# A change to a kernel

A Trainium2 kernel in raw Bass. Each change is traced through the code before it is run; then its result is given, and at the end why.

## The inputs

From the reference program:

~~~python
D_MODEL = 1024
BATCH = 1
SEQ = 512
DEPTH = 2
HEAD_DIM = 64
N_A_LAYERS = DEPTH // 2
N_B_LAYERS = DEPTH - N_A_LAYERS
MAIN_W = (3 * D_MODEL) // 4
DIFF_HEADS = MAIN_W // (2 * HEAD_DIM)
DIFF_W = DIFF_HEADS * 2 * HEAD_DIM
SB_HEADS = MAIN_W // HEAD_DIM
SB_W = SB_HEADS * HEAD_DIM
MEM_HEADS = 4
MEM_LEN = 256
MEM_W = D_MODEL - MAIN_W
MEM_HEAD_DIM = MEM_W // MEM_HEADS
MIX_W = DIFF_W + MEM_W
A_IN = 3 * DIFF_W + MEM_W + MIX_W
B_IN = SB_W + MEM_W + MIX_W
ROPE_DIM = HEAD_DIM // 4
ROPE_THETA = 500000.0
BLOCK = 128
EPS = 1e-6
CHUNK = 64
GM_WIDTH = 1024
GM_GROUPS = 4
GM_BLOCK = 128
MLA_HEADS = 8
MLA_NOPE = 128
MLA_ROPE = 64
MLA_VDIM = 128
MLA_QK_DIM = MLA_NOPE + MLA_ROPE
MLA_Q_RANK = 384
MLA_KV_RANK = 256
MLA_WIDTH = MLA_HEADS * MLA_VDIM
ROPE_THETA_2 = 10000.0
Q_BLOCK = 128
LRU_WIDTH = 1280
LRU_BLOCKS = 16
LRU_BW = LRU_WIDTH // LRU_BLOCKS
LRU_C = 8.0
CONV_W = 4
N_IN = sum(IN_SIZES)
_drawn_inputs = setup_inputs
def setup_inputs(seed=0):
    out = dict(first_inputs(seed))
    for name, value in second_inputs(seed + 1).items():
        if name != "x":
            out[name + "_2"] = value
    return out
def setup_inputs(seed=0):
    import zlib
    import numpy as np
    out = dict(_drawn_inputs(seed))
    spreads = {}
    factors = {'a_q_norm': 4.754,
     'a_k_norm': 4.111,
     'a_lambda_q1': 3.3,
     'a_lambda_k2': 8.0,
     'a_subln': 3.773,
     'kv_norm': 5.679,
     'b_norm': 5.498,
     'mem_norm': 8.0,
     'mem_q_norm': 8.0,
     'mem_k_norm': 8.0,
     'gm_ln_g_2': 40.288,
     'gm_ln_b_2': 42.424,
     'gm_bs_2': 36.8,
     'mla_q_norm_g_2': 23.371,
     'mla_kv_norm_g_2': 22.996,
     'lru_b_a_2': 64.0,
     'lru_b_x_2': 64.0,
     'post_norm_g_2': 23.032,
     'lru_conv_w_2': 4.9,
     'lru_conv_b_2': 8.0,
     'lru_w_a_2': 8.0,
     'lru_w_x_2': 8.0,
     'lru_lambda_2': 8.0,
     'w_proj_c_2': 4.444}
    for name, (base, spread) in spreads.items():
        noise = np.random.default_rng([zlib.crc32(name.encode()), seed]).standard_normal(out[name].shape)
        drawn = base * np.exp(spread * noise) if base else spread * noise
        out[name] = __import__('jax').numpy.asarray(drawn.astype(out[name].dtype))
    for name, factor in factors.items():
        out[name] = (out[name] * factor).astype(out[name].dtype)
    return out
~~~

## The kernel

This version passes the check below. Parts that the changes do not touch are left out, as marked.

~~~python
import math
import numpy as np
import concourse.bass as bass
from concourse import mybir
FP32 = mybir.dt.float32
FP32R = mybir.dt.float32r
INT32 = mybir.dt.int32
BF16 = mybir.dt.bfloat16
ACT = mybir.ActivationFunctionType
ALU = mybir.AluOpType
AX_X = mybir.AxisListType.X
P = 128
# ... lines 13 to 23 left out
LH = 8
# ... lines 25 to 52 left out
def branch_out(s, blocks):
    out, at = [], 0
    for d in range(KT):
        out.append(f"{s}.merge{d}")
        while at * 8 < blocks * (d + 1):
            out.append(f"{s}.proj{at}")
            at += 1
    return out
def layer_stream():
    out = names("ckv", KVR) + names("cq", QR) + ["kr", "zb0", "zb1"] + names("uv", 2) + names("up", 4)
    out += ["zb2", "up4", "up5", "zb3", "up6", "up7"] + names("zb", LH)[4:]
# ... lines 64 to 68 left out
    out += names("xc", LT) + names("lg", 4) + names("c.merge", KT) + names("zc", LT) + names("c.proj", LT)
# ... lines 70 to 72 left out
def beside_latent():
    gate = lambda t: [(2, None)] * 3 + [(2, ("zb", t))]
    pair = lambda p: [(3, ("q", 2 * p)), (3, ("q", 2 * p + 1)), (2, ("k", 2 * p)), (2, ("k", 2 * p + 1))]
    return gate(2) + pair(2) + gate(3) + pair(3) + gate(4) + gate(5) + gate(6) + gate(7)
BESIDE_LATENT = beside_latent()
# ... lines 78 to 102 left out
        if kind not in self.sems:
# ... lines 104 to 112 left out
    def after(self, *key):
        if not self.rehearsed:
            return self.sem("rehearsal"), 1
        kind, count = self.rehearsed[key, self.section]
        return self.sem(kind), count
class Part:
    COUNTED = frozenset("job read sq sq_used sums sums_used std ln_var half_var_used std_used raw raw_used nrm nrm_used "
                        "turned turned_used gate gate_used score score_used max exp beta rest_of prob ptp pt unit mix "
# ... lines 121 to 127 left out
    def after(self, *key):
        return self.signals.after(*self.named(key))
def build(nc, stream, x_in, mem_in, pos_in, const_in, tables_in, first_in, layer_in, rows_in, ws_in, out, plans):
# ... lines 131 to 183 left out
    qk = [[place("qk0", at_0 + 8704, [P, SEQ]), place("qk1", at_0 + 9216, [P, SEQ]), place("qk2", at_y + 9728, [P, SEQ]),
# ... lines 185 to 200 left out
    proj = [bank("proj0"), bank("proj1")]
    stat, turned = bank("stat"), bank("turned")
    score = [bank("score0"), bank("score1")]
    ptp, mix = bank("ptp"), bank("mix")
    apart = (score + proj, [ptp, turned])
    beside = (score + [turned, proj[1]], [ptp, ptp])
# ... lines 207 to 237 left out
    def token_bank(j, b):
        return proj[j % 2] if b < 2 else score[b - 2]
    def lru_bank(j, n):
        return token_bank(j, n % 8) if n % 8 < 4 else [ptp, mix, turned, stat][n - 4]
    def sum_bank(d):
        return (score + [ptp, mix, turned])[d][:, :]
    def c_gate(d):
        return xpad[:, d // 2, d % 2 * SEQ:d % 2 * SEQ + SEQ] if d < 4 else (gate if d < 6 else std)[:, d % 2, :]
    def tiles_of(kind):
        return {"diff": [[u] for u in range(DH)], "stick": [[2 * t, 2 * t + 1] for t in range(MT)],
                "mem": [[2 * t, 2 * t + 1] for t in range(2)], "mla": [[2 * t, 2 * t + 1] for t in range(LH // 2)]}[kind]
# ... lines 249 to 251 left out
    class Bases:
        def __init__(self, C, kinds):
            n = {w: C.n[w] for w in ("step", "map", "unit", "tile")}
            self.step, self.map, self.unit, self.tile = {}, {}, {}, {}
            for kind in kinds:
                for w, at in (("step", self.step), ("map", self.map), ("unit", self.unit), ("tile", self.tile)):
                    at[kind] = n[w]
                n["step"] += len(steps_of(kind))
                n["map"] += maps(kind) * len(steps_of(kind))
# ... lines 261 to 267 left out
    def run(kinds, ahead, now, after, begin=None, at=0):
# ... lines 269 to 286 left out
    def qn(hd):
        return qk[hd // 2 % 2][hd % 2]
    def kn(hd):
        return qk[hd // 2 % 2][2 + hd % 2]
    def b_gate(t):
        return yf2[:, t, :] if t < 6 else qk[0][t - 6][:, :]
    def pt_home(kind, u):
        n = u % (2 if kind == "diff" else 3)
        if kind == "mla":
# ... lines 296 to 309 left out
    def mix_of(kind, t, e):
        return stat if kind == "mla" and e or kind == "mem" and t else mix
# ... lines 312 to 316 left out
    def gate_units(kind, z):
        if kind == "mla":
            return sum(n for n, _ in BESIDE_LATENT[:z + 1])
# ... lines 320 to 324 left out
    def gate_done(kind, z):
        if kind == "mla":
            return BESIDE_LATENT[z][1]
        done = gate_units(kind, z) // 8
        return done - 1 if done > (gate_units(kind, z - 1) // 8 if z else 0) else None
    class Counts:
        def __init__(self):
            self.n = dict.fromkeys(("job", "sq", "norm", "turn", "head", "step", "map", "unit", "tile", "gate"), 0)
        def next(self, what):
            self.n[what] += 1
            return self.n[what] - 1
# ... lines 336 to 363 left out
    def pe_program(pe):
# ... lines 365 to 383 left out
        def hold(S, j, b):
            at = j % 2 if b < 2 else b
            if at in last_at:
                pe.wait_ge(*S.after("read", last_at[at]))
# ... lines 388 to 400 left out
        def job_units(S, C, W, pairs, cols=SEQ, at=None, n=0):
            j = C.next("job")
            at = (j % 2 if n < 2 else n) if at is None else at
            bank_ = proj[at] if at < 2 else lru_bank(j, n)
            if at in last_at:
                pe.wait_ge(*S.after("read", last_at[at]))
            last_at[at] = j
            for i, (name, lhsT, rhs, key) in enumerate(pairs):
# ... lines 409 to 411 left out
                begun, ins = products(bank_[:, 0:cols], lhsT, rhs, i == 0, i == len(pairs) - 1)
# ... lines 413 to 418 left out
        def job(S, C, W, pairs, cols=SEQ, n=0):
# ... lines 420 to 427 left out
        def full(S, C, W, name, src, key, cols=SEQ, release_=True):
# ... lines 429 to 433 left out
        def tokens(S, C, W, slots, src, key, width, blocks, first_tile=0, reads=False, places=None):
            j0 = C.n["job"]
            per = SLOT // width
            for n, name in enumerate(slots):
                s = W.slot(name)
                W.need(name)
                for b in range(blocks):
                    if n == 0 and places:
                        pe.wait_ge(*S.after("read", last_at.get(places[b], j0 - 1)))
# ... lines 443 to 460 left out
        def group(S, C, W, slots, src, key, joins=(0, 0, 0, 0)):
# ... lines 462 to 498 left out
        def squares(S, C, weights, n, cols=SEQ, between=None):
# ... lines 500 to 528 left out
        def heads(S, C, W, jobs, rotate, cols=SEQ, together=None, between=None):
# ... lines 530 to 560 left out
        def attention(S, C, parts, after=(), gates=None, begin=None, part=None):
# ... lines 562 to 564 left out
            b0 = C.n["map"]
            if C.n["turn"]:
                pe.wait_ge(*S.after("turned_used", C.n["turn"] - 1))
            def scores(kind, z, t, e, i):
                if e:
                    return
                if kind == "mla" and i == 0:
                    pe.wait_ge(*S.after("qk", t))
                n, opened = keys(kind, i), []
                for h in range(len(tiles_of(kind)[t])):
                    for m in range(maps(kind)):
                        b = C.next("map")
                        if b - b0 >= 4:
                            pe.wait_ge(*S.after("score_used", b - 4))
                        elif b - b0 == 3:
                            pe.wait_ge(*S.after("read", last_at[1]))
                        opened.append((b, *parts[kind][0](t, h, i, m, n)))
                for y_ in range(len(opened[0][1])):
                    for b, ops, mask in opened:
                        ins = mm(scores4[b % 4][:, 0:n], *ops[y_], y_ == 0, y_ == len(ops) - 1 and mask is None)
                        if mask is None:
                            ins.then_inc(*S.mark("scored", ("score", b)))
                for b, _, mask in opened:
                    if mask is not None:
                        mm(scores4[b % 4][:, n - P:n], mask_of("ident"), mask, False, True)\
                            .then_inc(*S.mark("scored", ("score", b)))
            def now(previous, kind, z, t, e, i):
                s = C.next("step")
                pe.wait_ge(*S.after("prob", s))
                at_bank, bank_ = copied_from(part, kind, z, s)
# ... lines 595 to 600 left out
                src = prob2[:, s % 4, :] if kind == "mla" else prob1[:, 2 * (s % 4) + (kind == "stick"), :]
                for kb in range(keys(kind, i) // P):
                    ins = nc.tensor.transpose(bank_[:, kb * P:kb * P + P], src[:, kb * P:kb * P + P],
# ... lines 604 to 609 left out
                if gates:
                    for _ in range(gate_units(kind, z) - (gate_units(kind, z - 1) if z else 0)):
                        next(gates)
            late = []
            def mixing():
# ... lines 615 to 617 left out
                width = P if kind in ("diff", "mla") else HD
# ... lines 619 to 624 left out
                for kb in range(nk):
                    q0 = 0 if kind == "mem" else kb * P
                    for e in heads_:
                        u = at.unit[kind] + unit_of(kind, t, e)
                        o = mix_of(kind, t, e)[0 if kind == "mla" else HD * e:P if width == P else HD * e + HD, q0:SEQ]
# ... lines 630 to 638 left out
            pe.wait_ge(*S.after("score_used", C.n["map"] - 1))
        S, C = first, Counts()
# ... lines 641 to 657 left out
        for l, s in enumerate("ab"):
# ... lines 659 to 689 left out
            gates = gate_jobs(S, C, W, names(s + ".gate", KT))
# ... lines 691 to 716 left out
            if s == "a":
                attention(S, C, {"diff": (diff_ops, lambda t, e, kb: v1[:, kb, t * P:t * P + P]), "mem": mem_part},
                          [(lambda kind, t: squares(S, C, c("ones"), 1), 2, "diff")], gates, memory_values, part=s)
            else:
                attention(S, C, {"stick": (stick_ops, lambda t, e, kb: v1[:, kb, t * P + HD * e:t * P + HD * e + HD]),
                                 "mem": mem_part}, gates=gates, begin=last_queries, part=s)
            for _ in range(2):
                next(gates)
# ... lines 725 to 740 left out
        for l in range(LAYERS):
# ... lines 742 to 782 left out
            for t in range(LH // 2):
# ... lines 784 to 787 left out
            for e in range(2):
                up(12 + QR * e, QR, 0)
                turn(S, C, c("swap_b"), n0 + LH // 2 - 2 + e)
            for e in range(2):
                up(18 + KVR * e, KVR, QR)
            def second_pair():
# ... lines 794 to 797 left out
                pe.wait_ge(*S.after("read", last_at[4]))
            def beside_units():
                for _, item in BESIDE_LATENT:
                    if item is None:
                        continue
                    what, t = item
                    if what == "zb":
                        s = W.slot(f"zb{t}")
                        yield from job_units(S, C, W, [(f"zb{t}", s(k * P, k * P + P), both(h, k, 0, SEQ), None)
                                                       for k in range(KT)], at=0)
                        W.finish(f"zb{t}")
                    elif what == "q":
# ... lines 810 to 815 left out
            def mla_ops(t, e, i, m, n):
                hd, lo = 2 * t + e, HD * e
                return [(qn(hd)[:, i * P:i * P + P], kn(hd)[:, 0:n]),
                        (qr[lo:lo + HD, t, i * P:i * P + P], kr[lo:lo + HD, 0:n])], mask_of("chunk")
            pe.wait_ge(*S.after("sums_used", C.n["norm"] - 1))
            attention(S, C, {"mla": (mla_ops, lambda t, e, kb: v2[:, kb, (2 * t + e) * P:(2 * t + e) * P + P])},
                      gates=beside_units(), begin=second_pair)
            def out_and_merge(s, blocks):
                for d in range(KT):
                    full(S, C, W, f"{s}.merge{d}", h, None, release_=False)
                    pairs = []
                    for k in range(blocks):
                        n = blocks * d + k
                        w = W.slot(f"{s}.proj{n // 8}")
                        pairs.append((f"{s}.proj{n // 8}", w(n % 8 * P, n % 8 * P + P), both(y, k, 0, SEQ),
                                      ("y", s, k) if d == 0 else None))
                    job(S, C, W, pairs)
                    after = [f"{s}.proj{blocks * (d + 1) // 8}", f"{s}.merge{d + 1}"] if d < KT - 1 else []
                    W.finish_at(min([W.at[n] for n in after] or [W.at[f"{s}.proj{blocks - 1}"] + 1]))
# ... lines 835 to 838 left out
            def mixed_tokens(d):
# ... lines 840 to 843 left out
                for n in range(TB):
                    if d == 0:
                        pe.wait_ge(*S.after("gv", n))
                    ins = mm(score[d % 2][:, n * P:n * P + P], gv[:, n, d * P:d * P + P], ws[:, d // 2, :], n == 0, n == TB - 1)
# ... lines 848 to 857 left out
            def lru_gates(half):
# ... lines 859 to 867 left out
                for g in range(2):
# ... lines 869 to 881 left out
                    for term, (u, v) in enumerate(TERMS):
                        for k, (j, bank_) in enumerate(jobs):
                            rows_ = slice(32 * k, 32 * k + 32)
                            ins = mm(bank_, w[u][rows_, :], y[rows_, t0 + 4, v, :], False, term == 2)
# ... lines 886 to 889 left out
                def across(pairs, start, stop):
                    for n, (g, k) in pairs:
                        w = block(12 + n)
                        for term, (u, v) in enumerate(TERMS):
                            for low in range(2):
                                rows_ = slice(HD * low, HD * low + HD)
                                j, bank_ = jobs[(g + low) % 2]
                                last = stop and (n, term) == (pairs[-1][0], 2)
                                ins = mm(bank_, w[u][rows_, :], y[rows_, t0 + k + low, v, :],
# ... lines 899 to 909 left out
                for g, (j, bank_) in enumerate(jobs):
                    products(bank_, block(10 + g), both(y, t0 + 4, 0, SEQ), False, False)
# ... lines 912 to 922 left out
            for d in range(KT):
                pairs = []
                for k in range(LT):
                    n = LT * d + k
                    w = W.slot(f"c.proj{n // 8}")
                    pairs.append((f"c.proj{n // 8}", w(n % 8 * P, n % 8 * P + P), both(y, k, 0, SEQ),
# ... lines 929 to 931 left out
            for at in range(4, 8):
                pe.wait_ge(*S.after("read", last_at.pop(at)))
# ... lines 934 to 939 left out
            for at in (2, 3):
                pe.wait_ge(*S.after("read", last_at.pop(at)))
# ... lines 942 to 946 left out
    def act_program(act):
# ... lines 948 to 961 left out
        def next_job(S, C, later=False):
            j = C.next("job")
            wanted[0] = plans.get(("released", j + 1 if later == "gate" else j), 0) + RING
            if not later:
                feed(wanted[0])
            return j
# ... lines 968 to 972 left out
        def squares(S, C, srcs, scale, cols=SEQ, jobs=False, tag=None, between=lambda i: None, behind=lambda i: None):
            if jobs:
                tables()
                next_job(S, C)
                plans["squares_at", tag] = C.n["sq"]
            for i, (src, key) in enumerate(srcs):
                if jobs and i + 1 < len(srcs):
                    between(i + 1)
                    next_job(S, C, i + 1 == len(srcs) - 1)
# ... lines 982 to 991 left out
        def root(S, C, scale, cols=SEQ, half=0, alone=False, eps=True):
            root_begun(S, C, scale, cols, half, alone, eps)
            root_ended(S, C, cols)
        def root_begun(S, C, scale, cols=SEQ, half=0, alone=False, eps=True):
# ... lines 996 to 1007 left out
        def root_ended(S, C, cols=SEQ, square=None):
# ... lines 1009 to 1015 left out
        def heads(S, C, n, cols=SEQ, together=False, between=None):
            for i in range(n + 1):
                if i < n:
                    j, k, t = next_job(S, C), C.next("head"), C.next("sq")
                    bank_ = token_bank(j, i if together and i < 4 else 0)
# ... lines 1021 to 1023 left out
                    nc.scalar.activation(raw[:, k % 2, 0:cols], bank_[:, 0:cols], ACT.Copy)\
# ... lines 1025 to 1027 left out
                    nc.scalar.activation(sq[:, t % 2, 0:cols], bank_[:, 0:cols], ACT.Square)\
                        .then_inc(*S.mark("squared", ("sq", t), ("read", j)))
# ... lines 1030 to 1033 left out
        def take(S, C, dst, func=ACT.Copy, cols=SEQ, keys_=(), waits=(), block=0, bank_=None, used=True, later=False, **more):
            j = next_job(S, C, later)
            if func != ACT.Copy:
                loaded[0] = None
            act.wait_ge(*S.after("job", j))
            for key in waits:
                act.wait_ge(*S.after(*key))
            src = token_bank(j, block) if bank_ is None else bank_
            nc.scalar.activation(dst, src[:, 0:cols], func, **more)\
                .then_inc(*S.mark("taken", *([("read", j)] if used else []), *keys_))
        def take_gate(S, C, func, block=0):
            g = C.next("gate")
            take(S, C, gate[:, g % 2, :], func, keys_=[("gate", g)], block=block,
                 waits=[("gate_used", g - 2)] if g >= 2 else [])
        def attention(S, C, kinds, after=(), gates=None, begin=None, behind=lambda: None, part=None):
            scores4 = beside[0]
            at = Bases(C, kinds)
            def prob(kind, s, m):
                return prob2[:, s % 4, :] if kind == "mla" else prob1[:, 2 * (s % 4) + m, :]
# ... lines 1053 to 1055 left out
            def breaks(kind, z, t, e, i):
                s, b, n = at.step[kind] + z, at.map[kind] + z, keys(kind, i)
                free(s)
                act.wait_ge(*S.after("score", b))
# ... lines 1060 to 1063 left out
            def exps(kind, z, t, e, i):
# ... lines 1065 to 1067 left out
                for m in range(maps(kind)):
                    b = at.map[kind] + z * maps(kind) + m
                    act.wait_ge(*S.after("max", b))
                    nc.scalar.activation(prob(kind, s, m)[:, 0:n], scores4[b % 4][:, 0:n], ACT.Exp,
                                         bias=small[:, 16 + b % 4:17 + b % 4],
                                         scale=(P + HD) ** -0.5 if kind == "mla" else HD ** -0.5,
                                         accum_out=small[:, 20 + b % 4:21 + b % 4])\
                        .then_inc(*S.mark("exps", ("exp", b), ("score_used", b)))
            def now(previous, kind, z, t, e, i):
                if gates and previous and gate_done(*previous[0:2]) is not None:
                    gates(previous[0], gate_done(*previous[0:2]))
# ... lines 1079 to 1086 left out
                dst = pt_blocks(kind, u, i, nk)
                nc.scalar.activation(dst, copied_from(part, kind, z, s)[1][:, 0:nk * P].rearrange("p (k q) -> p k q", k=nk), ACT.Copy)\
# ... lines 1089 to 1094 left out
            if kinds[0] in ("stick", "mla"):
# ... lines 1096 to 1098 left out
            C.n["unit"], C.n["map"] = at.end["unit"], at.end["map"]
        S, C = first, Counts()
        act.wait_ge(consts_loaded, 16 * N_CONSTS)
        act.wait_ge(*S.after("eps"))
        def memory_key(i):
            k = C.next("head")
            take(S, C, raw[:, k % 2, 0:MEM], cols=MEM, keys_=[("raw", k)], waits=[("raw_used", k - 2)])
# ... lines 1106 to 1110 left out
        def memory_values(l, banks):
            for b in range(2):
                take(S, C, vm[:, l, b, :], cols=MEM, keys_=[("vm", l, b)], block=b, bank_=banks and banks[b])
# ... lines 1114 to 1130 left out
        for l, s in enumerate("ab"):
# ... lines 1132 to 1139 left out
            else:
# ... lines 1141 to 1143 left out
                for b in range(2):
                    take(S, C, vm[:, 1, b, :], cols=MEM, keys_=[("vm", 1, b)], block=b, later=True)
                feed(wanted[0])
                root(S, C, 1.0 / HD, MEM, half=0)
                for t in range(MT):
                    take(S, C, k1[:, t, :], block=t if t < 4 else 0, later=t >= 4)
# ... lines 1150 to 1152 left out
            for a, z in ((0, 512), (512, 768)) if s == "a" else ((512, 768), (0, 512)):
                for b in range(TB):
                    take(S, C, v1[:, b, a:z], cols=z - a, keys_=[("values_ready", s)], block=b, later=s == "b" and z - a == 256)
# ... lines 1156 to 1161 left out
            else:
                heads(S, C, 2, between=lambda: take(S, C, q1[:, 0, :], keys_=[("qk_ready", s)]))
                for t in range(1, MT - 1):
                    take(S, C, q1[:, t, :], keys_=[("qk_ready", s)])
# ... lines 1166 to 1172 left out
            def raw_gate(kind, t):
                t = MT + t if kind == "mem" else t
                take(S, C, yf1[:, t, :], keys_=[("raw_gate", s, t)], bank_=proj[0], later="gate")
            def sigmoid_gate(kind, t):
                if kind == "mem":
                    return raw_gate(kind, t)
                take(S, C, yf1[:, t, :], ACT.Sigmoid, keys_=[("sigmoid", s, t)], bank_=proj[0], used=False, later="gate" if t < MT - 1 else True)
# ... lines 1180 to 1183 left out
            def last_queries():
                take(S, C, q1[:, MT - 1, :], bank_=proj[0], keys_=[("q_last", s)])
            if s == "a":
                tables()
                attention(S, C, ["diff", "mem"], [(mix_square, 1, "diff"), (lambda kind, t: root_begun(S, C, 1.0 / P), 2, "diff"),
                                                  (lambda kind, t: root_ended(S, C, square=yf1[:, KT - 1, :]), 3, "diff")],
                          raw_gate, begin=lambda: memory_values(0, (proj[0], mix)), part=s)
                silu(0)
            else:
                loaded[0] = None
                attention(S, C, ["stick", "mem"], gates=sigmoid_gate, begin=last_queries, part=s)
            loaded[0] = None
            take(S, C, yf1[:, KT - 1, :], ACT.Silu, keys_=[("silu", s, KT - 1)], bank_=proj[0], later=True)
            for t in range(1 if s == "a" else MT, MT + 1):
                silu(t)
            if s == "a":
                act.wait_ge(*S.after("unit", C.n["unit"] - 1))
                act.dma_start(memraw[:, :, :], mem_in).then_inc(mem_loaded, 16)
            squares(S, C, [(x[:, k, :], ("x", s, k)) for k in range(KT)], 1.0 / DM, jobs=True, tag=(first.part, s),
                    between=lambda i: memory_key(0) if s == "a" and i == 6 else None,
                    behind=lambda i: unscaled_upper(i) if s == "b" else None)
        act.dma_start(rot[:, :, :], tables_in).then_inc(cols_loaded, 16)
        for l in range(LAYERS):
            S, loaded[0] = layers[l], None
            tables()
            for n in range(QR + KVR):
                k = QR + n if n < KVR else n - KVR
                j = next_job(S, C)
                bank_ = token_bank(j, n if l and n < 4 else 0)
                act.wait_ge(*S.after("job", j))
                nc.scalar.activation(craw[:, k, :], bank_[:, :], ACT.Copy)\
                    .then_inc(*S.mark("raw_copied", ("craw", k)))
                nc.scalar.activation(latent_sq[:, n, :], bank_[:, :], ACT.Square)\
                    .then_inc(*S.mark("squared", ("latent_sq", n), ("read", j)))
            head0 = C.n["head"]
            def take_head():
                k = C.next("head")
                take(S, C, nrm[:, k % 2, :], keys_=[("nrm", k)], waits=[("nrm_used", k - 2)] if k >= head0 + 2 else [])
            if l:
                root(S, C, 1.0 / (P * KVR), alone=True)
            if l:
                take_head()
            else:
                next_job(S, C)
                C.next("head")
            if l == 0:
                root(S, C, 1.0 / (P * KVR), alone=True, eps=False)
                take(S, C, b_gate(0), keys_=[("b_raw", 0)])
            root(S, C, 1.0 / (P * QR), alone=True, eps=l > 0)
            if l == 0:
                loaded[0] = None
                act.wait_ge(*S.after("b_raw", 0))
                nc.scalar.activation(b_gate(0), b_gate(0), ACT.Silu).then_inc(*S.mark("taken", ("silu", "b", 0)))
            for t in range(1 if l == 0 else 0, 2):
                take(S, C, b_gate(t), ACT.Silu, keys_=[("silu", "b", t)])
            for g in range(2):
                for b in range(TB):
                    take(S, C, v2[:, b, g * 512:g * 512 + 512], keys_=[("values_ready",)], block=b)
            for t in range(LH // 2):
                take_head()
            for hd in range(2):
                take(S, C, qn(hd)[:, :])
            for hd in range(2):
                take(S, C, kn(hd)[:, :], keys_=[("qk", 0)])
            def second_pair():
                take(S, C, qn(2)[:, :], bank_=ptp)
# ... lines 1250 to 1256 stand in the diff
                    loaded[0] = None
                    act.wait_ge(*S.after("b_raw", t))
                    for k in (t - 1, t):
                        nc.scalar.activation(b_gate(k), b_gate(k), ACT.Silu).then_inc(*S.mark("taken", ("silu", "b", k)))
# ... lines 1261 to 1279 stand in the diff
            def out_and_merge():
                for d in range(KT):
                    take_gate(S, C, ACT.Sigmoid)
                    next_job(S, C)
            act.wait_ge(*S.after("unit", C.n["unit"] - 1))
            act.wait_ge(*S.after("mix_used", 2 * MT + 4 + (LH // 2) * (l + 1) - 1))
            if l < LAYERS - 1:
                act.dma_start(rot[:, :, :], tables_in).then_inc(cols_loaded, 16)
            act.dma_start(rows[:, :, :], rows_in[l, :, :, :]).then_inc(rows_loaded, 16)
            act.dma_start(ws[:, :, :], ws_in[l, :, 0:4, :]).then_inc(rows_loaded, 16)
            act.dma_start(bs[:, :], ws_in[l, :, 4:8, :].rearrange("p a n -> p (a n)")).then_inc(rows_loaded, 16)
            out_and_merge()
            for g in range(2):
                for b in range(TB):
                    take(S, C, gv[:, b, g * 512:g * 512 + 512], keys_=[("gv_raw", b, g)], block=b)
            for b in range(TB):
                act.wait_ge(*S.after("gv_var", b))
                loaded[0] = None
                nc.scalar.activation(small[:, 34 + 4 * b:35 + 4 * b], small[:, 33 + 4 * b:34 + 4 * b], ACT.Sqrt,
                                     bias=small[:, 0:1]).then_inc(*S.mark("gv_root", ("gv_std", b)))
            for d in range(KT):
                take(S, C, raw[:, d % 2, :], keys_=[("u", d)], waits=[("u_used", d - 2)] if d >= 2 else [])
                take_gate(S, C, ACT.Silu)
            out_and_merge()
            tables()
            lam = lcols[:, l, LAYER_COLS["lam"]:LAYER_COLS["lam"] + LT]
            nc.scalar.activation(lam8[:, 0, :], lam, ACT.Abs).then_inc(*S.mark("rates", ("rate0",)))
            act.wait_ge(*S.after("rate0"))
            nc.scalar.activation(lam8[:, 0, :], lam8[:, 0, :], ACT.Exp, scale=-1.0).then_inc(*S.mark("rates", ("rate1",)))
            act.wait_ge(*S.after("rate1"))
            nc.scalar.activation(lam8[:, 0, :], lam8[:, 0, :], ACT.Ln, bias=1.0).then_inc(*S.mark("rates", ("rate2",)))
            act.wait_ge(*S.after("xpad_zero"))
            for t in range(LT):
                take(S, C, xpad[:, t % 2, 3:3 + SEQ], keys_=[("xraw", t)],
                     waits=[("xraw_used", t - 2)] if t >= 2 else [("u_used", KT - 1)])
            act.wait_ge(*S.after("rates"))
            act.wait_ge(*S.after("std_used", C.n["norm"] - 1))
            for half in range(2):
                t0 = 5 * half
                for n in range(10):
                    t = t0 + (n % 4 if n < 8 else 4)
                    bank_ = lru_bank(C.n["job"], n)
                    if n in (0, 1, 2, 3, 8):
                        take(S, C, state[:, t, :], ACT.Sigmoid, keys_=[("r", t)], bias=lc(l, "b_a", t), bank_=bank_)
                    else:
                        take(S, C, ig[:, t % 4, :], ACT.Sigmoid, keys_=[("ig", t)],
                             waits=[("gx", t - 4)] if t >= 4 else [], bias=lc(l, "b_x", t), bank_=bank_)
            tables()
            ahead = C.n["job"]
            for t in range(LT):
                act.wait_ge(*S.after("r", t))
                act.wait_ge(*S.after("gx", t))
                nc.scalar.activation(late[:, t, 0, :], state[:, t, :], ACT.Exp, scale=lam8[:, 1, t:t + 1])\
                    .then_inc(*S.mark("decay", ("a2", t)))
                act.wait_ge(*S.after("a2", t))
                nc.scalar.activation(state[:, t, :], state[:, t, :], ACT.Exp, scale=lam8[:, 0, t:t + 1])\
                    .then_inc(*S.mark("decay", ("a", t)))
                if t % 4 == 3:
                    feed(plans["released", ahead + t // 4 + 1] + RING)
            for t in range(LT):
                loaded[0] = None
# ... lines 1341 to 1345 left out
            for d in range(KT):
                take(S, C, c_gate(d), ACT.Sigmoid, keys_=[("c_gate", d)], bank_=lru_bank(C.n["job"], d))
            for t in range(LT):
                take(S, C, sq[:, t % 2, :], ACT.Silu, keys_=[("z_gate", t)], waits=[("z_gate_used", t - 2)] if t >= 2 else [])
            for d in range(KT):
                next_job(S, C)
            tables()
            plans["squares_at", (l, "wo")] = C.n["sq"]
            for d in range(KT):
                j, t = next_job(S, C), C.next("sq")
                act.wait_ge(*S.after("job", j))
                nc.scalar.activation(mixed[:, d, :], proj[j % 2][:, :], ACT.Copy)\
# ... lines 1358 to 1360 left out
                nc.scalar.activation(sq[:, t % 2, :], proj[j % 2][:, :], ACT.Square)\
                    .then_inc(*S.mark("squared", ("sq", t), ("read", j)))
# ... lines 1363 to 1369 left out
    def dve_program(dve):
        chain = [0]
        def link(S, ins, *keys_):
            chain[0] += 1
            ins.then_inc(*S.mark("vector", ("v", chain[0]), *keys_))
            dve.wait_ge(*S.after("v", chain[0]))
        step = link
        def inverse(S, C, cols=SEQ, half=0, alone=None, into=None, eps=EPS, minus_half=None):
# ... lines 1378 to 1393 left out
        def split(S, dst, src, *keys_):
            link(S, nc.vector.tensor_copy(dst[:, 0, :], src))
            link(S, nc.vector.tensor_tensor(dst[:, 1, :], src, dst[:, 0, :].bitcast(FP32), ALU.subtract), *keys_)
        def norm_tile(S, dst, src, gain, s, cols, *keys_):
            link(S, scaled(tmp[:, 0:cols], src, gain, s))
            split(S, dst, tmp[:, 0:cols], *keys_)
        def norm_in(S, C, dst, src, gain, tag, inv=None, cols=SEQ, keep=None, free=None, aside=lambda k: None, own=False):
# ... lines 1401 to 1404 left out
            for k in range(KT):
# ... lines 1406 to 1408 left out
                if k == 0 and free is None:
                    link(S, scaled(dst[:, k, 0, 0:cols], src[:, k, 0:cols], gain(k), s), ("h_upper", *tag))
                    link(S, scaled(tmp[:, 0:cols], src[:, k, 0:cols], gain(k), s), *used)
                    link(S, nc.vector.tensor_tensor(dst[:, k, 1, 0:cols], tmp[:, 0:cols],
                                                    dst[:, k, 0, 0:cols].bitcast(FP32), ALU.subtract), ("h", *tag, k))
                else:
                    link(S, scaled(tmp[:, 0:cols], src[:, k, 0:cols], gain(k), s), *used)
                    split(S, dst[:, k, :, 0:cols], tmp[:, 0:cols], ("h", *tag, k))
# ... lines 1417 to 1426 left out
        def rotate(S, C, n, dst, *keys_):
# ... lines 1428 to 1432 left out
            step(S, nc.vector.tensor_tensor(dst, t, tmp[:, :], ALU.add), ("nrm_used", n), *keys_)
# ... lines 1434 to 1441 left out
        def heads(S, C, dsts, gains, rotated, ready, cols=SEQ):
            for _ in head_units(S, C, dsts, gains, rotated, ready, cols):
                pass
        def head_units(S, C, dsts, gains, rotated, ready, cols=SEQ):
            n0 = C.n["head"]
            for i in range(len(dsts) + 2):
                if 0 <= i - 2 < rotated:
                    rotate(S, C, n0 + i - 2, dsts[i - 2], ready[i - 2])
                if i < len(dsts):
# ... lines 1451 to 1454 left out
                    dst = nrm[:, n % 2, 0:cols] if i < rotated else dsts[i]
                    step(S, scaled(dst, raw[:, n % 2, 0:cols], gains[i], s),
                         ("raw_used", n), ("std_used", m), ("nrm", n), *([] if i < rotated else [ready[i]]))
                yield
        def attention(S, C, finish, aside=lambda kind, z: None, gates=None):
            kinds = list(finish)
            scores4, ptps = beside if gates else apart
            at = Bases(C, kinds)
            def scale(kind):
                return (P + HD) ** -0.5 if kind == "mla" else HD ** -0.5
            def prob(kind, s, m):
                return prob2[:, s % 4, :] if kind == "mla" else prob1[:, 2 * (s % 4) + m, :]
            def sticks(kind, z, t, e, i):
                s, b, n = at.step[kind] + z, at.map[kind] + z, keys(kind, i)
# ... lines 1469 to 1474 left out
            def maxima(kind, z, t, e, i):
                for m in range(maps(kind)):
                    b = at.map[kind] + maps(kind) * z + m
                    if b >= 4:
                        dve.wait_ge(*S.after("exp", b - 4))
                    dve.wait_ge(*S.after("score", b))
                    link(S, nc.vector.reduce_max(small[:, 24 + b % 4:25 + b % 4], scores4[b % 4][:, 0:keys(kind, i)],
                                                 AX_X))
                n, b = maps(kind), at.map[kind] + maps(kind) * z
                link(S, nc.vector.tensor_scalar(small[:, 16 + b % 4:16 + n + b % 4], small[:, 24 + b % 4:24 + n + b % 4],
                                                -scale(kind), None, ALU.mult), *[("max", b + m) for m in range(n)])
            def weights(kind, z, t, e, i):
                s, n, b = at.step[kind] + z, keys(kind, i), at.map[kind] + maps(kind) * z
# ... lines 1488 to 1499 left out
            def now(previous, kind, z, t, e, i):
                C.next("step")
                aside(kind, z)
                if gates and previous and gate_done(*previous[0:2]) is not None:
                    gates(previous[0], gate_done(*previous[0:2]))
# ... lines 1505 to 1510 left out
            run(kinds, ahead, now, [(lambda kind, t: finish[kind](t, at.tile[kind] + t), {"diff": 4, "mla": 2}.get(kind, 1), kind)
                                    for kind in kinds])
            C.n["map"], C.n["tile"] = at.end["map"], at.end["tile"]
            return at
        def gated(S, dst, tile, *key, of=mix):
            dve.wait_ge(*S.after("mix", tile))
            dve.wait_ge(*S.after("silu", *key))
            link(S, nc.vector.tensor_tensor(dst, of[:, :], dst, ALU.mult), ("mix_used", tile))
        def gated_pair(S, t, tile):
            dve.wait_ge(*S.after("mix", tile))
            for e in range(2):
                dve.wait_ge(*S.after("silu", "b", 2 * t + e))
                link(S, nc.vector.tensor_tensor(yf2[:, 2 * t + e, :], mix_of("mla", t, e)[:, :], b_gate(2 * t + e), ALU.mult),
                     *([("mix_used", tile)] if e else []))
        S, C = first, Counts()
# ... lines 1526 to 1581 left out
        for l, s in enumerate("ab"):
# ... lines 1583 to 1622 left out
            def diff_finish(t, tile):
                m = C.next("norm")
                w, dst = half_var[:, :], k1[:, t, :]
                dve.wait_ge(*S.after("std", m))
                link(S, scaled(dst, mix[:, :], small[:, 13:14], std[:, m % 2, :]), ("mix_used", tile), ("std_used", m))
                dve.wait_ge(*S.after("std_sq", m))
                link(S, nc.vector.tensor_tensor(w, w, yf1[:, KT - 1, :], ALU.mult))
                link(S, nc.vector.scalar_tensor_tensor(out=dst, in0=w, scalar=1.5, in1=dst, op0=ALU.add, op1=ALU.mult),
                     ("half_var_used", m))
            gate_job = C.n["job"] - KT
            def by_gate(kind, t):
# ... lines 1634 to 1636 left out
                link(S, nc.vector.tensor_tensor(yf1[:, t, :], yf1[:, t, :], proj[0][:, :], ALU.mult),
                     ("read", gate_job + t), ("silu", s, t))
# ... lines 1639 to 1647 left out
            if s == "a":
                at = attention(S, C, {"diff": diff_finish, "mem": lambda t, tile: None}, gates=lambda kind, t: None)
            else:
                at = attention(S, C, {"stick": lambda t, tile: gated(S, yf1[:, t, :], tile, "b", t),
# ... lines 1652 to 1662 left out
                for k in range(4):
                    mem_tile(1, k)
            for k in range(KT):
                if s == "a" and k == 4:
                    for i in range(4, KT):
                        mem_tile(1, i)
                    add_square(S, C.n["norm"], s, 2)
                if s == "a" and k == 6:
                    C.next("job")
                j = C.next("job")
                dve.wait_ge(*S.after("job", j))
                step(S, nc.vector.tensor_tensor(x[:, k, :], x[:, k, :], token_bank(j, k if k < 4 else 0)[:, :], ALU.add),
                     ("read", j), ("x", s, k))
                if s == "b" or k != 3:
                    add_square(S, C.n["norm"], s, k - 1)
                if s == "b" and k:
                    unscaled_lower(k - 1)
        unscaled_lower(KT - 1)
        inv = next_norm(S, C)
        for l in range(LAYERS):
            S = layers[l]
            norm_in(S, C, h, x, lambda k: lc(l, "pre", k), (), inv, own=l > 0)
            dve.wait_ge(cols_loaded, 16 * (l + 1))
            C.n["job"] += QR + KVR
            def add_latent(tag, acc, a, n):
                for i in range(l, n):
                    dve.wait_ge(*S.after("latent_sq", a + i))
                    done = [("added", tag)] if i == n - 1 else []
                    if i == 0:
                        link(S, nc.vector.scalar_tensor_tensor(out=acc, in0=gate[:, 1, :], scalar=-2.0 * EPS * n,
                                                               in1=latent_sq[:, a, :], op0=ALU.mult, op1=ALU.add), *done)
                    else:
                        link(S, nc.vector.tensor_tensor(acc, latent_sq[:, a, :] if l and i == 1 else acc,
                                                        latent_sq[:, a + i, :], ALU.add), *done)
            add_latent("ckv", raw[:, 1, :], 0, KVR)
            add_latent("cq", raw[:, 0, :], KVR, QR)
            n = C.next("head")
            j = C.next("job")
            if l == 0:
                dve.wait_ge(*S.after("job", j))
                link(S, nc.vector.tensor_tensor(nrm[:, n % 2, :], proj[j % 2][:, :], inv[1], ALU.mult),
                     ("nrm", n), ("read", j), ("std_used", inv[0]))
            for name, a, tiles in (("ckv", QR, KVR), ("cq", 0, QR)):
                m, sd = inverse(S, C, alone=1.0 / (P * tiles), eps=EPS if l else 0.0)
                for k in range(a, a + tiles):
                    dve.wait_ge(*S.after("craw", k))
                    link(S, scaled(craw[:, k, :], craw[:, k, :], lc(l, name, k - a), sd), ("std_used", m))
                    split(S, y[:, k, :, :], craw[:, k, :], ("c", k))
            dve.wait_ge(*S.after("nrm", n))
            rotate(S, C, n, kr[:, :], ("tails_ready",))
            C.n["job"] += 2 * TB + LH
            for t in range(LH // 2):
                C.next("job")
                n = C.next("head")
                rotate(S, C, n, qr[:, t, :], ("tails_ready",))
            C.n["job"] += 2 * LH
            last_up = C.n["job"] - 5
            def split_b(k):
                split(S, y[:, k, :, :], yf2[:, k, :], ("y", "b", k))
            def early(kind, z):
                if z in (19, 20, 21, 22, 27):
# ... lines 1724 to 1730 stand in the diff
                for d in range(KT):
                    C.next("job")
                    g, j = C.next("gate"), C.next("job")
                    dve.wait_ge(*S.after("gate", g))
                    dve.wait_ge(*S.after("job", j))
                    if s == "b":
                        step(S, nc.vector.tensor_tensor(merged[:, d, :], proj[j % 2][:, :], gate[:, g % 2, :], ALU.mult),
                             ("read", j), ("gate_used", g), ("merged", d))
                    else:
                        link(S, nc.vector.tensor_tensor(tmp[:, :], proj[j % 2][:, :], gate[:, g % 2, :], ALU.mult),
                             ("read", j), ("gate_used", g))
                        link(S, nc.vector.tensor_tensor(merged[:, d, :], merged[:, d, :], tmp[:, :], ALU.add),
                             ("merged", d))
            out_and_merge("b")
            dve.wait_ge(rows_loaded, 48 * (l + 1))
            link(S, nc.vector.memset(ws[HD:P, :, 0:HD], 0.0), ("ws",))
            C.n["job"] += 2 * TB
            for b in range(TB):
                bn = small[:, 50:62].rearrange("p (a n) -> p a n", a=2)
                for g in range(2):
                    dve.wait_ge(*S.after("gv_raw", b, g))
                    link(S, nc.vector.bn_stats(bn[:, g, :], gv[:, b, g * 512:g * 512 + 512]))
                link(S, nc.vector.bn_aggr(small[:, 32 + 4 * b:34 + 4 * b], small[:, 50:62]), ("gv_var", b))
            for b in range(TB):
                dve.wait_ge(*S.after("gv_std", b))
                sd = small[:, 34 + 4 * b:35 + 4 * b]
                link(S, nc.vector.reciprocal(sd, sd))
                v = gv[:, b, :]
                link(S, nc.vector.tensor_scalar(v, v, small[:, 32 + 4 * b:33 + 4 * b], sd, ALU.subtract, ALU.mult))
                link(S, nc.vector.tensor_tensor(v, v, rows[:, 0, :], ALU.mult))
                step(S, nc.vector.tensor_tensor(v, v, rows[:, 1, :], ALU.add), ("gv", b))
            for d in range(KT):
                C.n["job"] += 2
                g = C.next("gate")
                dve.wait_ge(*S.after("mixed_tokens", d))
                dve.wait_ge(*S.after("u", d))
                bias = bs[:, d // 2 * P:d // 2 * P + P].unsqueeze(1).broadcast_to((P, TB, P))
                link(S, nc.vector.tensor_tensor(tmp[:, :].rearrange("p (n q) -> p n q", n=TB),
                                                score[d % 2][:, :].rearrange("p (n q) -> p n q", n=TB), bias, ALU.add),
                     ("mixed_used", d))
                link(S, nc.vector.tensor_tensor(tmp[:, :], tmp[:, :], raw[:, d % 2, :], ALU.mult), ("u_used", d))
                dve.wait_ge(*S.after("gate", g))
                link(S, nc.vector.tensor_tensor(tmp[:, :], tmp[:, :], gate[:, g % 2, :], ALU.mult), ("gate_used", g))
                split(S, y[:, d, :, :], tmp[:, :], ("y", "a", d))
            out_and_merge("a")
            link(S, nc.vector.memset(xpad[:, :, 0:3], 0.0), ("xpad_zero",))
            dve.wait_ge(*S.after("rate2"))
            lam = lcols[:, l, LAYER_COLS["lam"]:LAYER_COLS["lam"] + LT]
            link(S, nc.vector.tensor_scalar(lam8[:, 1, :], lam, -1.0, 0.0, ALU.mult, ALU.max))
            link(S, nc.vector.tensor_tensor(lam8[:, 0, :], lam8[:, 0, :], lam8[:, 1, :], ALU.add))
            link(S, nc.vector.tensor_scalar(lam8[:, 1, :], lam8[:, 0, :], -16.0, None, ALU.mult))
            link(S, nc.vector.tensor_scalar(lam8[:, 0, :], lam8[:, 0, :], -8.0, None, ALU.mult), ("rates",))
            for t in range(LT):
                C.next("job")
                dve.wait_ge(*S.after("xraw", t))
                src, dst = xpad[:, t % 2, :], tmp[:, :]
                link(S, nc.vector.tensor_scalar(dst, src[:, 0:SEQ], lc(l, "conv", t), lc(l, "conv_b", t), ALU.mult, ALU.add))
                for k in range(1, 4):
                    link(S, nc.vector.scalar_tensor_tensor(out=dst, in0=src[:, k:k + SEQ], scalar=lc(l, "conv", LT * k + t),
                                                           in1=dst, op0=ALU.mult, op1=ALU.add),
                         *([("xraw_used", t)] if k == 3 else []))
                split(S, y[:, t, :, :], dst, ("xc", t))
# ... lines 1793 to 1816 left out
            for d in range(KT):
# ... lines 1818 to 1820 left out
                link(S, nc.vector.tensor_tensor(tmp[:, :], proj[j % 2][:, :], c_gate(d), ALU.mult), ("read", j))
# ... lines 1822 to 1890 left out
def lay_out(a):
# ... lines 1892 to 1915 left out
    for l in range(LAYERS):
        f = {}
        u, v, za, cq, ckv, kr, zb, xc, zc, ga, gb, gc = np.split(a["w_in_2"][l], np.cumsum(sizes)[:-1], axis=1)
# ... lines 1919 to 1921 left out
        uq = a["mla_w_uq_2"][l].reshape(QR, P, LH, 192)
        ukv = a["mla_w_ukv_2"][l].reshape(KVR, P, LH, 256)
        for g in range(2):
            f[f"uv{g}"] = ukv[:, :, 4 * g:4 * g + 4, 128:].transpose(1, 0, 2, 3).reshape(P, SLOT)
        blocks = [uq[k, :, 2 * t:2 * t + 2, 128:].reshape(P, P) for t in range(LH // 2) for k in range(QR)]
        for t in range(LH // 2):
# ... lines 1928 to 1931 left out
        put(f, "zb", full_tiles(zb))
# ... lines 1933 to 1953 left out
        for s, g, w in (("a", ga, a["w_proj_a_2"][l]), ("b", gb, a["w_proj_b_2"][l]), ("c", gc, a["w_proj_c_2"][l][LRU])):
            put(f, s + ".merge", full_tiles(g))
            n = w.shape[0] // P
            put(f, s + ".proj", packed([w[k * P:k * P + P, d * P:d * P + P] for d in range(KT) for k in range(n)]))
# ... lines 1958 to 1994 left out
~~~

## The check

Each version is built for the chip and then run in the instruction-level simulator with its race detector on. The run must end, and the outputs must be finite and agree with the reference within bounds. A version can fail by a data race, a semaphore race, a deadlock, NaN or inf, wrong values, a read of memory that it has not written, or a refusal by the build. The simulator fills memory that was never written with NaN and refuses most reads of bytes that still belong to an earlier tile.

## Change 1, to the kernel above

~~~diff
--- before.py
+++ after.py
@@ -1250,7 +1250,6 @@
                 take(S, C, qn(3)[:, :], bank_=proj[0])
                 take(S, C, kn(2)[:, :], bank_=mix)
                 take(S, C, kn(3)[:, :], bank_=stat, keys_=[("qk", 1)])
-            map0 = C.n["map"]
             silus = []
             def pair_of_silus():
                 for t in silus:
@@ -1261,19 +1260,9 @@
                 silus.clear()
             def latent_beside(kind, item):
                 what, t = item
-                if what == "zb":
-                    old = [("score", map0 + 23)] if t >= 6 else []
-                    if t % 2 == 0:
-                        take(S, C, b_gate(t), bank_=proj[0], later=True, keys_=[("b_raw", t)], waits=old)
-                        return
-                    take(S, C, b_gate(t), bank_=proj[0], later=True, keys_=[("b_raw", t)], waits=old)
+                next_job(S, C, later=True)
+                if what == "zb" and t % 2:
                     silus.append(t)
-                    return
-                old = ("score", map0 + 8 * (t // 2) - 9)
-                if what == "q":
-                    take(S, C, qn(t)[:, :], bank_=proj[0], later=True, waits=[old])
-                else:
-                    take(S, C, kn(t)[:, :], bank_=proj[0], later=True, waits=[old], keys_=[("qk", t // 2)])
             attention(S, C, ["mla"], gates=latent_beside, begin=second_pair, behind=pair_of_silus)
             latent_beside("mla", BESIDE_LATENT[-1][1])
             pair_of_silus()
@@ -1724,7 +1713,25 @@
                     if z == 19:
                         dve.wait_ge(*S.after("job", last_up))
                     split_b(z - 19 if z < 27 else 4)
-            attention(S, C, {"mla": lambda t, tile: gated_pair(S, t, tile)}, early, gates=lambda kind, t: None)
+            beside_jobs = iter(range(C.n["job"] - (LH - 2) - LH, C.n["job"]))
+            map0 = C.n["map"]
+            def latent_beside(kind, item):
+                what, t = item
+                j = next(beside_jobs)
+                dve.wait_ge(*S.after("job", j))
+                if what == "zb":
+                    if t >= 6:
+                        dve.wait_ge(*S.after("score", map0 + 23))
+                    link(S, nc.vector.tensor_copy(b_gate(t), proj[0][:, :]), ("read", j), ("b_raw", t))
+                    return
+                dve.wait_ge(*S.after("score", map0 + 8 * (t // 2) - 9))
+                dst = qn(t) if what == "q" else kn(t)
+                link(S, nc.vector.tensor_copy(dst[:, :], proj[0][:, :]), ("read", j), *([("qk", t // 2)] if what == "k" else []))
+            def latent_finish(t, tile):
+                if t == LH // 2 - 1:
+                    latent_beside("mla", BESIDE_LATENT[-1][1])
+                gated_pair(S, t, tile)
+            attention(S, C, {"mla": latent_finish}, early, gates=latent_beside)
             for k in range(5, KT):
                 split_b(k)
             def out_and_merge(s):
~~~

### Trace

1. The diff in order.
 - ACT, `map0` removed: the base for the old `score` waits.
 - ACT, `latent_beside`: six `zb` and eight `q`/`k` copies out of `proj[0]` go, with their `job` and `score` waits. `next_job(S, C, later=True)` and the append to `silus` for odd t stay.
 - DVE, new `beside_jobs`, `map0`, `latent_beside`: 14 `tensor_copy` from `proj[0]` into `b_gate(t)`, `qn(t)`, `kn(t)`, marking `read`, `b_raw` and `qk`.
 - DVE, new `latent_finish`: the last copy, then `gated_pair`. The attention call takes both functions.

2. Job numbers. Is `C.n["job"] - 14` the first beside job? `beside_latent` gives zb2 at z=3, q4,q5,k4,k5 at z=4..7 (units 3+3+2+2=10), and so on.
 - With the `None` entries kept, the list is 4+4+4+4+4*4 = 32 entries, one per step.
 - zb2 is entry 3; q4..k5 are 4..7; zb3 is 11; q6..k7 are 12..15; zb4..zb7 are 19, 23, 27, 31. That is 14 items.
 - The DVE count before attention ends with `C.n["job"] += 2 * LH`, while `2 * TB + LH` earlier holds the v jobs and all eight gates. So the last 14 counted jobs are the beside jobs, in the order PE issues them.
 - Cross-check: k7 is item 9, index N-14+9 = N-5, and the passing code has `last_up = C.n["job"] - 5`, awaited before y is overwritten. It agrees.

3. Iterator length. `now` calls `gates` for the previous step, so entries 0..30 give 13 items; entry 31 (zb7) is taken in `latent_finish` when t is 3. Total 14, with no StopIteration. Tile 3's finish follows the last step of tile 3, so zb6 (entry 27, called at z=28) is consumed before zb7.

4. Old contents of destinations. Could `qn(4)` be overwritten early?
 - `qn(4)` is `qk[0][0]`, read by tile 0's scores. Two heads times four i give maps 0..7. The wait is `map0 + 8*2 - 9` = map0+7.
 - For t=6 it is map0+15, tile 1's last map. For `b_gate(6)` and `b_gate(7)` it is map0+23, tile 2's last.
 - DVE `map0` is read before attention, the value `Bases(C, kinds)` uses for `at.map`. PE matmuls complete in program order by the Trainium skill's TensorE page, so the last mark covers earlier reads.

5. `b_gate(2..5)` is `yf2`, written with no wait but `job`. Could an earlier ACT access to aliased bytes be unordered now that DVE writes?
 - `second_pair` has ACT read `proj[0]` for `qn(3)`. PE's first beside job uses `at=0` and does `pe.wait_ge(*S.after("read", last_at[at]))`, so its completion follows that ACT instruction.
 - The Trainium skill's PSUM page gives ACT a strict FIFO queue; that alone is not a completion claim, but the earlier ACT producers are also awaited by PE through `qk`, `values_ready` and reads before these units. Placement lines are left out; the printed chain closes this as far as it can be followed.

6. PSUM bank. DVE reads `proj[0]` while PE fills it again? DVE waits `job` j, then marks `("read", j)`. PE's next `job_units` waits `read` of `last_at[0]` = j. `beside` holds `score + [turned, proj[1]]` and `ptp`, not `proj[0]`. The bank has one writer and one reader, alternating.

7. Silu. `pair_of_silus` waits `("b_raw", t)` for odd t, then handles t-1 and t. Does that cover even t? The copy of t-1 goes through `link`, which makes DVE wait on its own completion before later work, so `b_raw` 3 implies `b_raw` 2. `silu` is then awaited by `gated_pair` before reading. `b_raw` 0 remains ACT's own mark, under a different key.

8. PE reads of the copies. `scores` waits `("qk", t)` at i==0. DVE marks `("qk", t // 2)` on k4 and k5, and on k6 and k7. Two marks under one key also occurred with ACT. The k copies come after both q copies, each linked, so the count covers all four tiles.

9. Deadlock between PE and DVE. At now(z+1) DVE waits the job PE finishes in now(z).
 - PE now(z) needs `prob` z, which DVE's step for z supplies before now(z+1); the placement of `weights` sits in left-out lines 1505 to 1510.
 - In now(z+1) PE's next unit waits DVE's copy, issued in now(z+1) and needing job z and, for q/k, zb6 and zb7, an older `score`.
 - First trip: zb2 at PE z=3, DVE copies at z=4. Middle: k5 at z=7, copied at z=8, needed by tile 2 at z=16. k7 at z=15, copied at z=16, needed at z=24. The lookahead of four score banks is well below those eight steps.
 - `early` runs before `gates`; at z=19 it waits `last_up`, done by PE at z=15.

10. Deadlock through ACT. ACT may now block at `b_raw`. For zb3 DVE copies at z=12, requiring PE's job of z=11, which needs ACT work from earlier steps only. Tile 1's `gated_pair` comes after z=15. At the end DVE copies zb7 before `gated_pair(3)` waits `silu` 6 and 7, and ACT calls `pair_of_silus` after attention; no circle. The exact spot of `behind` is left out.

11. Feeding. ACT no longer waits `job` j. Does `feed` depend on that? `out_and_merge` already calls bare `next_job` and then feeds for the following job without awaiting the `proj` job it counts, so release ordering is not carried by the copy's wait. `later=True` keeps the same `wanted`.

12. Operands and tail. VectorE may read PSUM and write SBUF, one PSUM input each, four-byte data, `[P, SEQ]` both sides. After attention ACT waits `mix_used` of the last tile, which DVE posts after zb7, so the following DMAs keep their order.

13. Weighing. No fault emerges. The riskiest access is the DVE overwrite of `qn(t)`/`kn(t)`, closed by `dve.wait_ge(*S.after("score", map0 + 8 * (t // 2) - 9))`. What remains is queue order in left-out parts of `run` and `now`. The forecast is that it passes.

Verdict before the run: it passes the check (chance of passing: 85 in 100).

### Result

The version passed the check. It also gave the right result on a Trainium2 chip.

## Why change 1 passed

A near version deadlocked:

~~~text
DeadlockException: Deadlock detected!
simulate(): machine quiescent with 20 timeline(s) still parked — deadlock:
  core 0 I-1351: parked on SemWait { wait: SyncWait { sync_type: semaphore, id: 100, ant_name: Some("split_upper"), wait_mode: sem_ge_imm, wait_value: Some(108), wait_reg: None }, receive_overhead_ns: 35 }
  core 0 I-15611: parked on SemWait { wait: SyncWait { sync_type: semaphore, id: 122, ant_name: Some("run_vector"), wait_mode: sem_ge_imm, wait_value: Some(1009), wait_reg: None }, receive_overhead_ns: 8 }
[cut]
~~~

From that version to this one:

~~~diff
--- before.py
+++ after.py
@@ -1728,6 +1728,9 @@
                 dst = qn(t) if what == "q" else kn(t)
                 link(S, nc.vector.tensor_copy(dst[:, :], proj[0][:, :]), ("read", j), *([("qk", t // 2)] if what == "k" else []))
-            attention(S, C, {"mla": lambda t, tile: gated_pair(S, t, tile)}, early, gates=latent_beside)
-            latent_beside("mla", BESIDE_LATENT[-1][1])
+            def latent_finish(t, tile):
+                if t == LH // 2 - 1:
+                    latent_beside("mla", BESIDE_LATENT[-1][1])
+                gated_pair(S, t, tile)
+            attention(S, C, {"mla": latent_finish}, early, gates=latent_beside)
             for k in range(5, KT):
                 split_b(k)
~~~

The place most easily broken is the last gate, `zb7`. During the steps `now` calls `gates` for the previous step, so 13 of the 14 copies are issued there and entry 31 remains. `gated_pair` for t = 3 waits `silu` of b_gate 6 and 7. ACT makes both only in `pair_of_silus`, after `b_raw` 7, and that mark is now posted by DVE's `tensor_copy`.

`latent_finish` calls `latent_beside("mla", BESIDE_LATENT[-1][1])` before `gated_pair` when `t == LH // 2 - 1`, so DVE posts `b_raw` 7 before it waits for the silu.

The near version made that call after `attention(...)` returned, thus behind `gated_pair(3)`. DVE then waits for silu 6, ACT for `b_raw` 7, and the copy stands behind DVE's own wait. The wait on `run_vector` 1009 would fit ACT's on `b_raw` 7, but also PE's on the `read` that the same copy marks, since `link` marks "vector"; the message names no engine and no key.

In the kernel before the change ACT made this copy itself, ahead of `pair_of_silus()`, so no DVE copy stood in the chain. The deciding rule comes from the code: an in-order program cannot wait for work that needs its own later instruction.

The trace in hindsight. The forecast was right. Step 10 decided it: "DVE copies zb7 before `gated_pair(3)` waits `silu` 6 and 7", which is exactly what the near version reversed. Step 10 tried tiles 1 and 3 but left out tile 2, whose `zb5` (entry 23) is copied at z=24 and must precede `gated_pair(2)`. Steps 3, 9 and 10 rested on left-out parts of `run`, `now` and `weights`, and step 5 on left-out placements. The pass settles the simulator's side of those doubts, and the chip run gave the right result.

To carry over. When copies move to another engine, check that the last one, issued outside the loop, stands in that engine's program before its own wait for a result made from the copy.
